# A change to a kernel

A Trainium2 kernel in Tile. Each change is traced through the code before it is run; then its result is given, and at the end why.

## The inputs

From the reference program:

~~~python
D_MODEL = 1024
BATCH = 1
SEQ = 512
DEPTH = 2
DEC_BATCH = 8
DEC_SEQ = 1
PAST_LEN = 1024
PAGE_SIZE = 128
N_A_LAYERS = DEPTH // 2
N_B_LAYERS = DEPTH - N_A_LAYERS
HG_HEADS = 8
HG_DK = D_MODEL // HG_HEADS
HG_DV = D_MODEL // HG_HEADS
HG_CHUNK = 64
N_Q_HEADS = 16
N_KV_HEADS = 4
GROUP = N_Q_HEADS // N_KV_HEADS
HEAD_DIM = D_MODEL // N_Q_HEADS
WINDOW = 128
D_FF = 4 * D_MODEL
ROPE_THETA = 10000.0
EPS = 1e-6
ATTN_SCALE = 1.0 / math.sqrt(HEAD_DIM)
kernel_name = "yoco_hgrn2_swa_sink_decoder_step"
F32 = jnp.float32
_drawn_inputs = setup_inputs
def setup_inputs(seed: int = 0) -> dict:
    key = jax.random.key(seed)
    ks = jax.random.split(key, 32)
    n = lambda k, shape, s: jax.random.normal(k, shape, dtype=F32) * s
    D = D_MODEL
    return {
        "x_prompt": n(ks[0], (BATCH, SEQ, D), 1.0),
        "x_sample": n(ks[1], (DEC_BATCH, DEC_SEQ, D), 1.0),
        "c_prompt": n(ks[2], (BATCH, D), 1.0),
        "c_sample": n(ks[3], (DEC_BATCH, D), 1.0),
        "state_hgrn": n(ks[4], (N_A_LAYERS, DEC_BATCH, HG_HEADS, HG_DK, HG_DV), 0.3),
        "cache_k": n(ks[5], (DEC_BATCH, WINDOW, N_KV_HEADS, HEAD_DIM), 1.0),
        "cache_v": n(ks[6], (DEC_BATCH, WINDOW, N_KV_HEADS, HEAD_DIM), 1.0),
        "w_ada": n(ks[7], (DEPTH, D, 6 * D), 0.5 * D ** -0.5),
        "b_ada": n(ks[8], (DEPTH, 6 * D), 0.02),
        "norm1_g": 1.0 + n(ks[9], (DEPTH, D), 0.02),
        "norm2_g": 1.0 + n(ks[10], (DEPTH, D), 0.02),
        "hg_w_in": n(ks[11], (N_A_LAYERS, D, 4 * D), D ** -0.5),
        "hg_w_out": n(ks[12], (N_A_LAYERS, D, D), D ** -0.5),
        "hg_lower_bounds": n(ks[13], (N_A_LAYERS, D), 0.1),
        "hg_gn_g": 1.0 + n(ks[14], (N_A_LAYERS, HG_DV), 0.02),
        "kv_w_ada": n(ks[15], (D, 2 * D), 0.5 * D ** -0.5),
        "kv_b_ada": n(ks[16], (2 * D,), 0.02),
        "kv_norm_g": 1.0 + n(ks[17], (D,), 0.02),
        "w_kv": n(ks[18], (D, 2 * N_KV_HEADS * HEAD_DIM), D ** -0.5),
        "k_norm_g": 1.0 + n(ks[19], (HEAD_DIM,), 0.02),
        "w_q": n(ks[20], (N_B_LAYERS, D, N_Q_HEADS * HEAD_DIM), D ** -0.5),
        "q_norm_g": 1.0 + n(ks[21], (N_B_LAYERS, HEAD_DIM), 0.02),
        "sinks": n(ks[22], (N_B_LAYERS, N_Q_HEADS), 0.5),
        "w_o": n(ks[23], (N_B_LAYERS, N_Q_HEADS * HEAD_DIM, D), (N_Q_HEADS * HEAD_DIM) ** -0.5),
        "w_up": n(ks[24], (DEPTH, D, D_FF), D ** -0.5),
        "w_down": n(ks[25], (DEPTH, D_FF, D), D_FF ** -0.5),
    }
def setup_inputs(seed=0):
    import zlib
    import numpy as np
    out = dict(_drawn_inputs(seed))
    spreads = {}
    factors = {'norm1_g': 2.794,
     'norm2_g': 4.55,
     'hg_gn_g': 8.0,
     'kv_norm_g': 8.929,
     'k_norm_g': 7.855,
     'q_norm_g': 64.0,
     'sinks': 64.0,
     'kv_b_ada': 2.837}
    for name, (base, spread) in spreads.items():
        noise = np.random.default_rng([zlib.crc32(name.encode()), seed]).standard_normal(out[name].shape)
        drawn = base * np.exp(spread * noise) if base else spread * noise
        out[name] = __import__('jax').numpy.asarray(drawn.astype(out[name].dtype))
    for name, factor in factors.items():
        out[name] = (out[name] * factor).astype(out[name].dtype)
    return out
~~~

## The kernel

This version passes the check below. Parts that the changes do not touch are left out, as marked.

~~~python
from contextlib import ExitStack
import concourse.bass as bass
import concourse.tile as tile
from concourse import mybir
from concourse.masks import make_identity
from concourse._compat import with_exitstack
F32 = mybir.dt.float32
F32R = mybir.dt.float32r
U32 = mybir.dt.uint32
AF = mybir.ActivationFunctionType
ALU = mybir.AluOpType
AX = mybir.AxisListType
P = 128
D = 1024
KT = D // P
L = 512
NS = 8
T = L + NS
HEADS = 8
NB = L // P
FF = 4096
NQ, NKV, HD = 16, 4, 64
GROUP = NQ // NKV
EPS = 1e-6
LEVELS = (1, 2, 4, 8, 16)
WB = 3
TCARGS = dict(schedule_with_timeline_sim=True)
HALVES = ((0, 256), (256, 520))
SH1, SC1, G1, SH2, SC2, G2 = range(6)
KVSH, KVSC = 12, 13
def _ap(base, offset, dims):
    return bass.AP(base.tensor, base.offset + offset, [list(base.ap[0])] + [list(d) for d in dims])
@with_exitstack
def yoco_kernel(ctx: ExitStack, tc: tile.TileContext, I, O, dbg=None):
    nc = tc.nc
    pe, dve, act, pool, sp = nc.tensor, nc.vector, nc.scalar, nc.gpsimd, nc.sync
    def open_pool(stack, name, bufs=1, psum=False, side=None):
        if psum:
            return stack.enter_context(tc.tile_pool(name=name, bufs=bufs, space=bass.MemoryType.PSUM))
        return stack.enter_context(tc.tile_pool(name=name, bufs=bufs, side=side))
# ... lines 41 to 45 left out
    def bank(tag):
        return banks[tag].tile([P, 512], F32, name=f"ps_{tag}")
    def ps():
        return bank("c")
    def ps1():
        return bank("e")
    def dump(name, ap):
        if dbg is not None and name in dbg:
            sp.dma_start(out=dbg[name], in_=ap)
    ident = cst.tile([P, P], F32, name="ident")
    make_identity(nc, ident)
    ones = cst.tile([P, P], F32, name="ones")
    pool.memset(ones, 1.0)
    X = cst.tile([P, KT, T], F32, name="X")
    A = cst.tile([P, 2, KT, T], F32R, name="A")
    MOD = cst.tile([P, 14, KT, 9], F32, name="MOD")
    cT = cst.tile([P, 3, KT, 32], F32, name="cT")
    BT = cst.tile([P, 112], F32, name="BT")
    GT = cst.tile([P, 49], F32, name="GT")
    lbt = cst.tile([P, 2, KT], F32, name="lbt")
    acc = cst.tile([P, 5 * P], F32, name="acc")
    pool.memset(acc[:, T:], 0.0)
    pool.memset(cT, 0.0)
    snks = cst.tile([P, 2], F32, name="snks")
    pool.memset(snks, 0.0)
    expo = cst.tile([P, 8], F32, name="expo")
# ... lines 72 to 74 left out
    KVN = GT[:, 32:40]
    GN = GT[:, 48:49]
    def bc(ap, axis, n):
        a = ap.unsqueeze(axis)
        s = list(a.shape)
        s[axis] = n
        return a.broadcast_to(s)
    def ada_load(vec, half):
        if vec < 12:
            src = I["w_ada"][vec // 6, :, (vec % 6) * D + half * 512:(vec % 6) * D + half * 512 + 512]
        else:
            src = I["kv_w_ada"][:, (vec - 12) * D + half * 512:(vec - 12) * D + half * 512 + 512]
        src = src.rearrange("(r k p) f -> r p k f", p=P, k=4)
        for r in range(2):
            wt = adas["p"].tile([P, 4, 512], F32, name=adas.get("n", "adaw"))
            sp.dma_start(out=wt, in_=src[r])
            yield wt
    def ada(slices, wts=None, wait=False):
        acc_ps = bank("d" if wts else "e")
        n = len(slices)
        for i, (vec, half) in enumerate(slices):
            for r, wt in enumerate(wts or ada_load(vec, half)):
                for kk in range(4):
                    pe.matmul(acc_ps[32 * kk:32 * kk + 32, :], cT[:, i, 4 * r + kk, :], wt[:, kk, :],
                              start=(i == 0 and r == 0), stop=(i == n - 1 and r == 1))
            if i < n - 1 or wait:
                yield
        sb = acc[:, 0:512] if wts else tmp.tile([P, 512], F32, name="adasb", bufs=1, tag="dg")
        act.copy(sb, acc_ps)
        tp = ps1()
        for t in range(4):
            pe.transpose(out=tp[:, t * P:(t + 1) * P], in_=sb[:, t * P:(t + 1) * P], identity=ident)
        red = tmp.tile([P, 4, 27], F32, name="adared", bufs=1)[:, :, 0:9 * n]
        dve.tensor_reduce(red, tp.rearrange("p (t g j) -> p t j g", t=4, g=4)[:, :, 0:9 * n, :], axis=AX.X, op=ALU.add)
        for i, (vec, half) in enumerate(slices):
            ks = slice(half * 4, half * 4 + 4)
            b = BT[:, vec * 8 + half * 4:vec * 8 + half * 4 + 4]
            dst = MOD[:, vec, ks, :]
            dve.tensor_tensor(dst, red[:, :, 9 * i:9 * i + 9], bc(b, 2, 9), ALU.add)
            g = {SC1: N1[0], SC2: N2[0], 6 + SC1: N1[1], 6 + SC2: N2[1], KVSC: KVN}.get(vec)
            if g is not None:
                dve.scalar_tensor_tensor(dst, dst, 1.0, bc(g[:, ks], 2, 9), ALU.add, ALU.mult)
        yield
    def ada_steps(*vecs, wait=False):
        slices = [(v, h) for v in vecs for h in range(2)]
        return [it for i in range(0, len(slices), 3) for it in [ada(slices[i:i + 3], None, wait)] * (len(slices[i:i + 3]) + wait)]
    def square_acc(j, h):
        a, b = HALVES[h]
        if j == 0:
            act.activation(acc[:, a:b], X[:, 0, a:b], AF.Square)
        else:
            sq = tmp.tile([P, 264], F32, name="sq", tag="t")
            act.activation(sq[:, 0:b - a], X[:, j, a:b], AF.Square)
            dve.tensor_tensor(acc[:, a:b], acc[:, a:b], sq[:, 0:b - a], ALU.add)
    def rstd_bcast(h):
        a, b = HALVES[h]
        t0, nt = ((0, 2), (2, 3))[h]
        pm = ps()
        for t in range(nt):
            pe.matmul(pm[:, t:t + 1], acc[:, (t0 + t) * P:(t0 + t + 1) * P], ones[:, 0:1], start=True, stop=True)
        return rstd_from(pm[:, 0:nt], h)
    def rstd_from(sums, h):
        nt = sums.shape[1]
        a, b = HALVES[h]
        rs = tmp.tile([P, 2, 3], F32, name="rs", bufs=2)
        dve.tensor_scalar(rs[:, 0, 0:nt], sums, 1.0 / D, EPS, ALU.mult, ALU.add)
        pool.tensor_tensor(rs[:, 1, 0:nt], rs[:, 0, 0:nt], expo[:, 0:nt], ALU.pow)
        dg = tmp.tile([P, 4, P], F32, name="dg", bufs=1, tag="dg")
        dve.tensor_tensor(dg[:, 0:nt], bc(ident, 1, nt), bc(rs[:, 1, 0:nt], 2, P), ALU.mult)
        rb = ps()
        pe.matmul(rb[:, 0:b - a], ones, dg.rearrange("p a b -> p (a b)")[:, 0:b - a], start=True, stop=True)
        return rb[:, 0:b - a]
    def split_into(dst_hi, dst_lo, src, lo_eng=None):
        act.copy(dst_hi, src)
        (lo_eng or dve).tensor_tensor(dst_lo, src, dst_hi.bitcast(F32), ALU.subtract)
    def modulate(A, rb, h, va, vb, js=range(KT), pooled=True):
        a = HALVES[h][0]
        for j in js:
            t = tmp.tile([P, 264], F32, name="h0", tag="t")[:, 0:256]
            dve.scalar_tensor_tensor(t, X[:, j, a:a + 256], MOD[:, va, j, 8:9], rb[:, 0:256], ALU.mult, ALU.mult)
            hi, lo = A[:, 0, j, a:a + 256], A[:, 1, j, a:a + 256]
            if pooled and (h == 0 or j % 2):
                act.activation(t, t, AF.Identity, bias=MOD[:, vb, j, 8:9])
                split_into(hi, lo, t, pool)
            else:
                act.activation(hi, t, AF.Identity, bias=MOD[:, vb, j, 8:9])
                dve.scalar_tensor_tensor(lo, t, MOD[:, vb, j, 8:9], hi.bitcast(F32), ALU.add, ALU.subtract)
            if h and j == js[0]:
                ks = slice(js[0], js[-1] + 1)
                hs = tmp.tile([P, KT, NS], F32, name="hs", bufs=1)[:, ks]
                dve.tensor_tensor(hs, X[:, ks, L:T], MOD[:, va, ks, 0:NS], ALU.mult)
                dve.tensor_tensor(hs, hs, bc(rb[:, 256:264], 1, len(js)), ALU.mult)
                dve.tensor_tensor(hs, hs, MOD[:, vb, ks, 0:NS], ALU.add)
                split_into(A[:, 0, ks, L:T], A[:, 1, ks, L:T], hs)
    def norm_modulate(h, va, vb):
        modulate(A, rstd_bcast(h), h, va, vb)
    def load_w(src, raw=None):
        nk, cols = src.shape[0] // P, src.shape[1]
        raw = (wp.tile([P, 2048], F32, name="wraw") if raw is None else raw)[:, 0:nk * cols].rearrange("p (k f) -> p k f", k=nk)
        sp.dma_start(out=raw, in_=src.rearrange("(k p) f -> p k f", p=P))
        return raw
    def split_w(raw, lo_eng=None, w=None):
        nk, cols = raw.shape[1], raw.shape[2]
        if w is None:
            w = wp.tile([P, 2, 1024], F32R, name="wsp", bufs=WB)[:, :, 0:nk * cols]
        w = w.rearrange("p s (k f) -> p s k f", k=nk)
        split_into(w[:, 0], w[:, 1], raw, lo_eng)
        return w
    def mm_half(w, A, h, k0=0):
        a, b = HALVES[h]
        nk = w.shape[2]
        m = bank("ab"[h])
        for k in range(nk):
            for wi, ai in ((0, 0), (0, 1), (1, 0)):
                pe.matmul(m[:, 0:b - a], w[:, wi, k, :], A[:, ai, k0 + k, a:b],
                          start=(k == 0 and wi == 0 and ai == 0), stop=(k == nk - 1 and wi == 1))
        return m[:, 0:b - a]
    def residual(m, j, h, vg):
        a = HALVES[h][0]
        xv = X[:, j, a:a + 256]
        dve.scalar_tensor_tensor(xv, m[:, 0:256], MOD[:, vg, j, 8:9], xv, ALU.mult, ALU.add)
        if h:
            t = tmp.tile([P, NS], F32, name="xst")
            dve.tensor_tensor(t, m[:, 256:264], MOD[:, vg, j, 0:NS], ALU.mult)
            dve.tensor_tensor(X[:, j, L:T], X[:, j, L:T], t, ALU.add)
    def project(wsrc, A, vg, k0=0, nk=KT, fs=range(KT), by_half=False, lo_eng=None, after=None, done=None, ws=None, swap=False):
        for hs in (((0,), (1,)) if by_half else ((1, 0) if swap else (0, 1),)):
            raw = {}
            for j in fs:
                if ws:
                    w = ws[j]
                else:
                    if j // 2 not in raw:
                        cols = [f for f in fs if f // 2 == j // 2]
                        raw[j // 2] = load_w(wsrc[k0 * P:(k0 + nk) * P, cols[0] * P:(cols[-1] + 1) * P]), cols[0]
                    r, f0 = raw[j // 2]
# ... lines 211 to 217 left out
    def mlp(l, ups, fill, after, done=None, wide=None):
        U = {}
        def up_tile(u, j, h, w):
            a, b = HALVES[h]
            m = mm_half(w, A, h)
            r = tmp.tile([P, 264], F32, name="rl", bufs=2)[:, 0:b - a]
            act.activation(r, m, AF.Relu)
            dve.tensor_tensor(r, r, r, ALU.mult)
            split_into(u[:, 0, j, a:b], u[:, 1, j, a:b], r)
        def up_chunk(c):
            u = ups[c % 2].tile([P, 2, KT, T], F32R, name="u")
# ... lines 229 to 234 left out
            for g in groups:
                for h in range(2):
                    for j in g:
                        if j // 2 not in raw:
                            raw[j // 2] = load_w(wsrc[:, (j // 2) * 256:(j // 2 + 1) * 256])
                        if h == 0:
                            w[j] = split_w(raw[j // 2][:, :, (j % 2) * P:(j % 2 + 1) * P],
                                           pool if c == 0 and j < 5 else None, w0[:, j] if c == 0 and j < w0.shape[1] else None)
                        up_tile(u, j, h, w[j])
                for _ in range(-(-len(fill) // (9 - 3 * (c - 1) - g[0] // 3 if c else 10 + (g[0]==0)))):
                    next(fill.pop(0))
            U[c] = u
        def down_chunk(c):
            project(I["w_down"][l, c * D:(c + 1) * D, :], U.pop(c), 6 * l + G2, by_half=(c == 3 and l == 0), swap=(c == 3 and l == 1),
                    after=after if c == 3 else None, done=done if c == 3 else None)
        up_chunk(0)
        for c in range(1, 4):
# ... lines 252 to 254 left out
    with ExitStack() as st:
        sup = open_pool(st, "sup")
        adas["p"] = open_pool(st, "adaS", 8)
        C = sup.tile([72, P], F32, name="C")
        sp.dma_start(out=C[0:64, :], in_=I["c_sample"].rearrange("j (k p) -> (j k) p", p=P))
        sp.dma_start(out=C[64:72, :], in_=I["c_prompt"].rearrange("j (k p) -> (j k) p", p=P))
        xs = sup.tile([NS, D], F32, name="xs")
        xt = sup.tile([P, NB, D], F32, name="xt")
# ... lines 263 to 265 left out
        BR = sup.tile([112, P], F32, name="BR")
        GR = sup.tile([49, P], F32, name="GR")
# ... lines 268 to 277 left out
        sig = sup.tile([72, P], F32, name="sig")
        act.activation(sig, C, AF.Sigmoid)
        dve.tensor_tensor(sig, sig, C, ALU.mult)
        p0 = ps()
        pe.transpose(out=p0[:, 0:72], in_=sig, identity=ident[0:72, 0:72])
        for i in range(3):
            dve.tensor_copy(cT[:, i, :, 9 * i:9 * i + 9], p0[:, 0:72].rearrange("p (j k) -> p k j", k=KT))
        p1 = ps()
        pe.transpose(out=p1[:, 0:112], in_=BR, identity=ident[0:112, 0:112])
        pe.transpose(out=p1[:, 112:161], in_=GR, identity=ident[0:49, 0:49])
        dve.tensor_copy(BT, p1[:, 0:112])
        dve.tensor_copy(GT, p1[:, 112:161])
        sums = sup.tile([P, 5], F32, name="sums")
        dve.memset(sums, 0.0)
        for n in range(5):
            src = xt[:, n, :] if n < NB else xs
            sq = A[0:src.shape[0], 0].rearrange("p k t -> p (k t)")[:, 0:D]
            act.activation(sq, src, AF.Square, accum_out=sums[0:src.shape[0], n:n + 1])
        for j in range(KT):
            pj = bank("ab"[j % 2])
            for n in range(NB):
                pe.transpose(out=pj[:, n * P:(n + 1) * P], in_=xt[:, n, j * P:(j + 1) * P], identity=ident)
            dve.tensor_copy(X[:, j, 0:L], pj)
        p2 = ps()
        for j in range(KT):
            pe.transpose(out=p2[:, j * NS:(j + 1) * NS], in_=xs[:, j * P:(j + 1) * P], identity=ident[0:NS, 0:NS])
# ... lines 304 to 311 left out
        lm = sup.tile([P, 4, KT], F32, name="lm")
# ... lines 313 to 317 left out
        dve.tensor_tensor(lbt[:, 0], lm[:, 3], lm[:, 3], ALU.subtract)
        dve.tensor_scalar(lbt[:, 1], lbt[:, 0], -1.0, 1.0, ALU.mult, ALU.add)
    dump("X0", X)
    with ExitStack() as st:
        hg = open_pool(st, "hg")
        hg2 = open_pool(st, "hg2", 2)
        adas["p"] = open_pool(st, "adaA", 2)
        o32 = hg.tile([P, HEADS, T], F32, name="o32")
        masks = hg.tile([P, 1 + len(LEVELS), 32], F32, name="masks")
        sp.dma_start(out=masks, in_=I["hg_masks"].rearrange("l s t -> s l t"))
        masks_u = masks.bitcast(U32)
        for b4 in range(4):
            sp.dma_start(out=snks[32 * b4:32 * b4 + 8, :], in_=I["sinks"][0].rearrange("(v r) -> r v", r=8))
        dlt = hg.tile([P, 12], F32, name="dlt")
        sp.dma_start(out=dlt, in_=I["hg_delta"])
        smps = [(hg.tile([P, 2, 2, 4, 16], F32, name=f"skv{i}"), hg.tile([P, 2, 32], F32, name=f"sq{i}")) for i in range(2)]
# ... lines 334 to 336 left out
        kTs = [hg.tile([P, P], F32R, name=f"skT{i}") for i in range(2)]
        for t in kTs:
            pool.memset(t.bitcast(F32), 0.0)
        fss = [hg.tile([P, 2, NS], F32, name=f"fs{i}") for i in range(2)]
        atts = [hg.tile([P, NB, P], F32, name=f"att{i}") for i in range(2)]
# ... lines 342 to 344 left out
        def proj(grp, head, act_A):
            if first and grp < 2:
                w = split_w(first.pop(0))
            else:
                w = split_w(load_w(win[:, grp * D + head * P:grp * D + (head + 1) * P]))
            for h in range(2):
                yield HALVES[h], mm_half(w, act_A, h)
        def proj_head(hd, out):
            KQ = hg2.tile([P, 2, T], F32, name="KQ")
            E = hg2.tile([P, 2, T], F32, name="E")
            V = hg2.tile([P, T], F32, name="V")
            pool.memset(E[:, 0, 0:L], 1.0)
            for (a, b), m in proj(1, hd, A):
                s = hg2.tile([P, 264], F32, name="sg")[:, 0:b - a]
                act.activation(s, m, AF.Sigmoid)
                act.activation(E[:, 1, a:b], s, AF.Identity, scale=lbt[:, 1, hd:hd + 1], bias=lbt[:, 0, hd:hd + 1])
                act.activation(KQ[:, 0, a:b], E[:, 1, a:b], AF.Identity, scale=-1.0, bias=ones[:, 0:1])
                yield
            for (a, b), m in proj(0, hd, A):
                s = hg2.tile([P, 264], F32, name="sg")[:, 0:b - a]
                act.activation(s, m, AF.Sigmoid)
                dve.tensor_tensor(KQ[:, 1, a:b], m, s, ALU.mult)
                yield
            for (a, b), m in proj(2, hd, A):
                act.copy(V[:, a:b], m)
                if a == 0:
                    yield
            i, (skv, sq), fs = hd % 2, smps[hd // 2 % 2], fss[hd // 2 % 2]
            sh = hg2.tile([P, 2, NS], F32R, name="sh")
            for z, src in enumerate((KQ[:, 0, L:T], V[:, L:T])):
                hi = sh[:, z].bitcast(F32)
                g = skv[:, z, i, :, 0:NS]
                pool.tensor_copy(sh[:, z], src)
                pool.tensor_copy((g[:, 0:2], g[:, 0::2])[z], bc(hi, 1, 2))
                pool.tensor_tensor((g[:, 2:4], g[:, 1::2])[z], bc(src, 1, 2), bc(hi, 1, 2), ALU.subtract)
            pool.tensor_copy(sq[:, i, 0:NS], KQ[:, 1, L:T])
            pool.tensor_copy(fs[:, i, :], E[:, 1, L:T])
            out[hd] = KQ, E, V
            yield
        def gram(lhs, rhs, g):
            for c in range(NB):
                for r in range(0, P, 32):
                    sl = slice(c * P + r, c * P + r + 32)
                    pe.matmul(g[r:r + 32, c * 32:(c + 1) * 32], lhs[:, sl], rhs[:, sl], start=True, stop=True)
            return g[:, 0:NB * 32].rearrange("p (c t) -> p c t", c=NB)
        def scan_head(h, KQ, E, V):
            att = atts[h % 2]
            diag = hg2.tile([P, NB, 32], F32, name="diag")
            vT = bank("d")
            for c in range(NB):
                pe.transpose(out=vT[:, c * P:(c + 1) * P], in_=V[:, c * P:(c + 1) * P], identity=ident)
            vts = hg2.tile([P, L], F32, name="vts", bufs=1)
            act.copy(vts, vT)
            g = gram(KQ[:, 0, :], KQ[:, 1, :], ps())
            dve.tensor_tensor(diag, g, bc(masks[:, 0], 1, NB), ALU.mult)
            big = {}
            for li, m in enumerate((1, 2, 4, 8, 16, 32, 64)):
                nb = L // (2 * m)
                dims = [[2 * m, nb], [T + m, 2], [1, m]]
                QK = hg2.tile([P, L], F32, name="QK", bufs=3)
                dve.tensor_tensor(_ap(QK, 0, [[2 * m, nb], [m, 2], [1, m]]), _ap(KQ, 0, dims), _ap(E, 0, dims), ALU.mult)
                tot = _ap(E, T + 2 * m - 1, [[2 * m, nb], [-m, 2], [0, m]])
                dve.tensor_tensor(_ap(E, 0, dims), _ap(E, 0, dims), tot, ALU.mult)
                if m <= 16:
                    if m in (1, 4, 16):
                        yield
                        pair = ps()
                    g = gram(QK, QK, pair[:, li % 2 * P:])
                    dve.copy_predicated(diag, bc(masks_u[:, 1 + li, :], 1, NB), g)
                else:
                    big[m] = QK
            g = ps()
            for c in range(NB):
                q = big[64][:, c * P:(c + 1) * P]
                pe.matmul(g[0:64, c * 64:(c + 1) * 64], q[:, 0:64], q[:, 64:128], start=True, stop=True)
            for c in range(NB):
                for b in range(2):
                    q = big[32][:, c * P + 64 * b:c * P + 64 * b + 64]
                    pe.matmul(g[64 * b:64 * b + 32, 256 + c * 32:256 + (c + 1) * 32], q[:, 0:32], q[:, 32:64],
                              start=True, stop=True)
            act.copy(att[0:64, :, 64:128], g[0:64, 0:256].rearrange("p (c t) -> p c t", c=NB))
            for b in range(2):
                act.copy(att[64 * b:64 * b + 32, :, 64 * b + 32:64 * b + 64],
                         g[64 * b:64 * b + 32, 256:384].rearrange("p (c t) -> p c t", c=NB))
            for r in range(0, P, 32):
                act.copy(att[r:r + 32, :, r:r + 32], diag[r:r + 32])
            dve.tensor_tensor(KQ[:, :, 0:L], KQ[:, :, 0:L], E[:, :, 0:L], ALU.mult)
            yield
            kT = bank("d")
            for c in range(NB):
                pe.transpose(out=kT[:, c * P:(c + 1) * P], in_=KQ[:, 0, c * P:(c + 1) * P], identity=ident)
            kts = hg2.tile([P, L], F32, name="kts", bufs=1)
            act.copy(kts, kT)
            yield
            kv = bank("d")
            for c in range(NB):
                pe.matmul(kv[:, c * P:(c + 1) * P], kts[:, c * P:(c + 1) * P], vts[:, c * P:(c + 1) * P],
                          start=True, stop=True)
            S = hg2.tile([P, NB, P], F32, name="S", bufs=1)
            act.copy(S[:, 0], kv[:, 0:P])
            for c in range(1, NB):
                dve.scalar_tensor_tensor(S[:, c], S[:, c - 1], E[:, 1, c * P + P - 1:c * P + P], kv[:, c * P:(c + 1) * P],
                                         ALU.mult, ALU.add)
            d = sp.dma_start(out=O["hg_p"][0, 0, h], in_=S[:, NB - 1])
            with tc.issue_after(d.ins):
                for cache, out in (("cache_k", "k_s"), ("cache_v", "v_s")):
                    sp.dma_start(out=O[out][h, 0:P - 1].rearrange("j h d -> (j h d)").rearrange("(r c) -> r c", r=16),
                                 in_=I[cache][h, 1:P].rearrange("j h d -> (j h d)").rearrange("(r c) -> r c", r=16))
            yield
            po = ps()
            for c in range(NB):
                cs = slice(c * P, (c + 1) * P)
                pe.matmul(po[:, cs], att[:, c, :], vts[:, cs], start=True, stop=(c == 0))
                if c:
                    pe.matmul(po[:, cs], KQ[:, 1, cs], S[:, c - 1], start=False, stop=True)
            sq = hg2.tile([P, NB, P], F32, name="osq", bufs=1)
            ms = hg2.tile([P, NB], F32, name="oms")
            for c in range(NB):
                act.activation(sq[:, c], po[:, c * P:(c + 1) * P], AF.Square, accum_out=ms[:, c:c + 1])
            dve.tensor_scalar(ms, ms, 1.0 / P, EPS, ALU.mult, ALU.add)
            pool.tensor_tensor(ms, ms, expo[:, 0:NB], ALU.pow)
            dve.tensor_tensor(sq, po.rearrange("p (c v) -> p c v", c=NB), bc(ms, 2, P), ALU.mult)
            yield
            pt = bank("d")
            for c in range(NB):
                pe.transpose(out=pt[:, c * P:(c + 1) * P], in_=sq[:, c, :], identity=ident)
            act.activation(o32[:, h, 0:L], pt, AF.Copy, scale=GN)
            yield
        def sample_pair(p):
            (skv, sq), fs = smps[p % 2], fss[p % 2]
            S = hg.tile([P, 2, NS, P], F32, name="Ss")
            for i in range(2):
                sp.dma_start(out=S[:, i], in_=I["state_hgrn"][0, :, 2 * p + i].rearrange("b d v -> d b v"))
                for b in range(NS):
                    act.activation(S[:, i, b], S[:, i, b], AF.Copy, scale=fs[:, i, b:b + 1])
            tp = ps1()
            for z in range(2):
                pe.transpose(out=tp[:, z * P:(z + 1) * P], in_=skv[:, z].rearrange("p i g b -> p (i g b)"), identity=ident)
            for i in range(2):
                act.copy(kTs[i][64 * i:64 * i + 64], tp[64 * i:64 * i + 64, 0:P])
            vx = hg2.tile([P, NS, P], F32R, name="vx", bufs=1)
            for b in range(NS):
                act.activation(vx[:, b], tp[:, P:2 * P], AF.Copy, scale=dlt[:, b:b + 1])
            for i in range(2):
                for b in range(2):
                    yield
                    kv = ps1()
                    pe.matmul(kv, kTs[i], vx[:, 4 * b:4 * b + 4, :], start=True, stop=True)
                    sv = S[:, i, 4 * b:4 * b + 4, :]
                    dve.tensor_tensor(sv, sv, kv.rearrange("p (b v) -> p b v", b=4), ALU.add)
                sp.dma_start(out=O["hg_s"][0, :, 2 * p + i].rearrange("b d v -> d b v"), in_=S[:, i])
            yield
            po = ps1()
            for i in range(2):
                for b in range(2):
                    r = 64 * i + 32 * b
                    pe.matmul(po[r:r + 32, :], sq[:, i, :], S[:, i, 4 * b:4 * b + 4, :], start=True, stop=True)
            oo = hg2.tile([P, 4, P], F32, name="oo", bufs=1)
            dve.tensor_tensor(oo, po.rearrange("p (b v) -> p b v", b=4), bc(dlt[:, 8:12], 2, P), ALU.mult)
            od = hg2.tile([P, P], F32, name="od", bufs=1)
            dve.tensor_reduce(od, oo.rearrange("p b v -> p v b"), axis=AX.X, op=ALU.add)
            osq = hg2.tile([P, P], F32, name="odq", bufs=1)
            ms = hg2.tile([P, 1], F32, name="odm")
            act.activation(osq, od, AF.Square, accum_out=ms)
            dve.tensor_scalar(ms, ms, 1.0 / P, EPS, ALU.mult, ALU.add)
            pool.tensor_tensor(ms, ms, expo[:, 0:1], ALU.pow)
            act.activation(od, od, AF.Copy, scale=ms)
            yield
            pt = ps1()
            pe.transpose(out=pt[:, 0:P], in_=od, identity=ident)
            act.activation(o32[:, 2 * p:2 * p + 2, L:T].rearrange("p i (c r) -> p i c r", c=2),
                           _ap(pt, 0, [[64, 2], [36, 2], [1, 4]]), AF.Copy, scale=GN)
            yield
        def gates(heads):
            for hd in heads:
                for (a, b), m in proj(3, hd, A):
                    s = hg2.tile([P, 264], F32, name="sg")[:, 0:b - a]
                    act.activation(s, m, AF.Sigmoid)
                    dve.tensor_tensor(s, m, s, ALU.mult)
                    pool.tensor_tensor(o32[:, hd, a:b], o32[:, hd, a:b], s, ALU.mult)
                    yield
        ready = {}
        for _ in proj_head(0, ready):
            pass
        fillA = ada_steps(G1, SH2, SC2, wait=True)
        pairs = [sample_pair(p) for p in range(4)]
        at_chain = {}
        for k, c in enumerate((0, 2, 4, 5, 14, 16, 18, 19)):
            at_chain[c] = fillA[k]
        for p, c in enumerate((7, 20, 30, 42)):
            for k in range(7):
                at_chain[c + k] = pairs[p]
        with tc.manual_schedule(engines={mybir.EngineType.PE}):
            scans, chain = [], 0
            for hd in range(HEADS):
                dense = proj_head(hd + 1, ready) if hd < HEADS - 1 else gates(range(6))
                scans.append(scan_head(hd, *ready.pop(hd)))
                for _ in dense:
                    for sc in list(scans):
                        if next(sc, 0) == 0:
                            scans.remove(sc)
                    if chain in at_chain:
                        next(at_chain.pop(chain), None)
                    chain += 1
            for sc in scans:
                for _ in sc:
                    pass
            for c in sorted(at_chain):
                next(at_chain[c], None)
        for _ in gates((6, 7)):
            pass
        dump("o32", o32)
        for j in range(HEADS):
            split_into(A[:, 0, j, :], A[:, 1, j, :], o32[:, j, :])
        project(I["hg_w_out"][0], A, G1, by_half=True, after=square_acc, done=lambda h: norm_modulate(h, SC2, SH2))
    dump("X1", X)
    rbs = acc[:, 0:T]
    stR = ctx.enter_context(ExitStack())
# ... lines 563 to 568 left out
    rope = kvp.tile([P, 2, 5, HD], F32, name="rope")
    gkq = kvp.tile([P, 2, HD], F32, name="gkq")
    Kt = kvp.tile([P, 5, NKV, HD], F32, name="Kt")
    Vt = kvp.tile([P, 5, NKV, HD], F32, name="Vt")
    wkv = []
    def load_kv():
# ... lines 575 to 578 left out
        w_all = upA.tile([P, 2, KT, T], F32R, name="u").rearrange("p a b c -> p (a b c)")
        for half in range(2):
            raw = load_w(I["w_kv"][:, half * 256:(half + 1) * 256], adas["p"].tile([P, 2048], F32, name="adaw"))
# ... lines 582 to 584 left out
            wkv.append([w[:, :, k, :] for k in range(KT)])
            yield
    loader = load_kv()
    def square_and_load(j, h):
        square_acc(j, h)
        if (j, h) in ((2, 0), (5, 0)):
            next(loader)
    def kv_norm(h):
        a, b = HALVES[h]
        rb = rstd_bcast(h)
        act.copy(rbs[:, a:b], rb)
        modulate(A, rb, h, KVSC, KVSH)
    with ExitStack() as st:
# ... lines 598 to 600 left out
        mlp(0, (upA, upB), fill, square_and_load, kv_norm, lambda: upB.tile([P, 2, KT, T], F32R, name='u').rearrange('p a b c -> p (a b c)')[:, 0:8192].rearrange('p (j s f) -> p j s f', j=4, s=2))
        adas.update(p=wp, n="wraw")
    dump("X2", X)
    A2 = upB.tile([P, 2, KT, T], F32R, name="u")
    with ExitStack() as st:
        H2 = HD // 2
        def head_rms(src, nr, tag):
            s3 = src.rearrange("p (h d) -> p h d", d=HD)
            sq = kvp2.tile([P, 256], F32, name="hsq", bufs=1)
            sqv = sq[0:nr].rearrange("p (h d) -> p h d", d=HD)
            act.activation(sqv, s3, AF.Square)
            ms = kvp2.tile([P, 4], F32, name=tag, bufs=4)
            m = ms[0:nr]
            dve.tensor_reduce(m, sqv, axis=AX.X, op=ALU.add)
            dve.tensor_scalar(m, m, HD * EPS, None, ALU.add)
            pool.tensor_tensor(m, m, expo[0:nr, 0:4], ALU.pow)
            return m
        def rotate(src, nr, n, dst):
            s3 = src.rearrange("p (h d) -> p h d", d=HD)
            sw = kvp2.tile([P, 256], F32, name="hsw", bufs=1)[0:nr]
            dve.tensor_tensor(sw.rearrange("p (h c d) -> p h c d", c=2, d=H2),
                              _ap(src, H2, [[HD, 4], [-H2, 2], [1, H2]]),
                              bc(rope[0:nr, 1, n].rearrange("p (c d) -> p c d", c=2), 1, 4), ALU.mult)
            dve.tensor_tensor(dst, s3, bc(rope[0:nr, 0, n], 1, 4), ALU.mult)
            pool.tensor_tensor(dst, dst, sw.rearrange("p (h d) -> p h d", d=HD), ALU.add)
        def load_tok_w(src):
            raw = load_w(src)
            ws = [split_w(raw[:, 4 * q:4 * q + 4]) for q in range(2)]
            return [ws[k // 4][:, :, k % 4, :] for k in range(KT)]
        def tok_proj(A, w, n):
            nr = P if n < NB else NS
            cs = slice(n * P, n * P + nr)
            m = bank("a")
            for k in range(KT):
                for ai, wi in ((0, 0), (0, 1), (1, 0)):
                    pe.matmul(m[0:nr, 0:256], A[:, ai, k, cs], w[k][:, wi, :],
                              start=(k == 0 and ai == 0 and wi == 0), stop=(k == KT - 1 and ai == 1))
            return m[0:nr, 0:256]
        def keys_values(n, half):
            nr = P if n < NB else NS
            m = tok_proj(A, wkv[half], n)
            if half:
                act.copy(Vt[0:nr, n], m.rearrange("p (h d) -> p h d", d=HD))
                return
            rs = head_rms(m, nr, "krs")
            kn = kvp2.tile([P, NKV, HD], F32, name="qt")[0:nr]
            dve.tensor_tensor(kn, m.rearrange("p (h d) -> p h d", d=HD), bc(rs, 2, HD), ALU.mult)
            pool.tensor_tensor(kn, kn, bc(gkq[0:nr, 0], 1, NKV), ALU.mult)
            rotate(kn.rearrange("p h d -> p (h d)"), nr, n, Kt[0:nr, n])
        for n, half in ((0, 0), (1, 0), (0, 1), (1, 1)):
# ... lines 651 to 663 left out
        g = gkq[:, 1]
        pool.tensor_tensor(rope[:, 0], rope[:, 0], bc(g, 1, 5), ALU.mult)
        for z in range(2):
            sv = rope[:, 1, :, z * H2:(z + 1) * H2]
            pool.tensor_tensor(sv, sv, bc(g[:, (1 - z) * H2:(2 - z) * H2], 1, 5), ALU.mult)
        at = open_pool(st, "at")
        at2 = open_pool(st, "at2", 2)
        amask = at.tile([P, 3, P], F32, name="amask")
        sp.dma_start(out=amask, in_=I["att_masks"].rearrange("c s t -> s c t"))
        snk = at.tile([P, 2, NQ], F32, name="snk")
        sp.dma_start(out=snk[:, 0], in_=I["sinks"][0].partition_broadcast(P))
        dve.tensor_scalar(snk[:, 1], snk[:, 0], -1.0, None, ALU.mult)
        kTs = [at.tile([P, 2, L], F32R, name=f"kT{i}") for i in range(2)]
        dV = at.tile([P, NB, NKV, HD], F32, name="dV")
        pool.tensor_tensor(dV[:, 1:NB], Vt[:, 1:NB], Vt[:, 0:NB - 1], ALU.subtract)
        def keys(kvh):
            kT = kTs[kvh % 2]
            tp = ps()
            kd = at2.tile([P, NB, 2, HD], F32, name="kd", bufs=1)
            pool.tensor_copy(kd, bc(Kt[:, 0:NB, kvh], 2, 2))
            for n in range(NB):
                pe.transpose(out=tp[:, n * P:(n + 1) * P], in_=kd[:, n].rearrange("p a d -> p (a d)"), identity=ident)
            split_into(kT[:, 0], kT[:, 1], tp)
        def queries(kvh, n, w):
            m = tok_proj(A2, w, n)
            rs = head_rms(m, P, "qrs")
            qt = kvp2.tile([P, GROUP, HD], F32, name="qt")
            rotate(m, P, n, qt)
            return rs, qt
        def scores(kvh, n, rs, qt):
            kT = kTs[kvh % 2]
            tp = ps()
            for hp in range(2):
                pe.transpose(out=tp[:, hp * P:(hp + 1) * P], in_=qt[:, 2 * hp:2 * hp + 2].rearrange("p a d -> p (a d)"),
                             identity=ident)
            qT = at2.tile([P, 2, 256], F32R, name="qT")
            split_into(qT[:, 0], qT[:, 1], tp[:, 0:256])
            sc = at2.tile([P, GROUP, P], F32, name="sc", bufs=4)
            k0 = max(0, n - 1) * P
            wd = (n + 1) * P - k0
            gvs = [bank("b")[:, 0:2 * wd].rearrange("p (e t) -> p e t", e=2) for _ in range(2)]
            for hp in range(2):
                for i, (qi, ki) in enumerate(((0, 0), (0, 1), (1, 0))):
                    for e in range(2):
                        r = slice(64 * e, 64 * e + 64)
                        pe.matmul(gvs[e][:, hp], qT[r, qi, hp * P:(hp + 1) * P], kT[r, ki, k0:k0 + wd],
                                  start=(i == 0), stop=(i == 2))
            for e, gv in enumerate(gvs):
                sv = sc[:, e::2, :]
                if n:
                    act.copy(sv, gv[:, :, P:2 * P])
                    dve.copy_predicated(sv, bc(amask[:, 0].bitcast(U32), 1, 2), gv[:, :, 0:P])
                else:
                    dve.tensor_tensor(sv, gv, bc(amask[:, 2], 1, 2), ALU.add)
            hs = slice(GROUP * kvh, GROUP * (kvh + 1))
            mx = at2.tile([P, 3, GROUP], F32, name="mx", bufs=3)
# ... lines 720 to 722 left out
            for h in range(GROUP):
                act.activation(sc[:, h], sc[:, h], AF.Exp, scale=rs[:, h:h + 1], bias=mx[:, 0, h:h + 1],
                               accum_out=mx[:, 2, h:h + 1])
            dve.tensor_tensor(mx[:, 1], snk[:, 0, hs], mx[:, 0], ALU.add)
            act.activation(mx[:, 1], mx[:, 1], AF.Exp)
            dve.tensor_tensor(mx[:, 2], mx[:, 2], mx[:, 1], ALU.add)
            dve.reciprocal(mx[:, 2], mx[:, 2])
            pool.tensor_tensor(sc, sc, bc(mx[:, 2], 2, P), ALU.mult)
            return sc
        def values(kvh, n, sc):
            pt = ps()
            for h in range(GROUP):
                pe.transpose(out=pt[:, h * P:(h + 1) * P], in_=sc[:, h], identity=ident)
            ptv = pt.rearrange("p (h t) -> p h t", h=GROUP)
            pc = at2.tile([P, 2, GROUP, P], F32, name="pc")
            dve.tensor_tensor(pc[:, 1], ptv, bc(amask[:, 1], 1, GROUP), ALU.mult)
            if n:
                act.copy(pc[:, 0], ptv)
            po = bank("d")
            for b in ((0, 1) if n else (1,)):
                for e in range(2):
                    v = (Vt if b == 0 or n == 0 else dV)[:, n - 1 + b, kvh, :]
                    pe.matmul(po[64 * e:64 * e + 64, 0:256], v, pc[:, b, e::2, :],
                              start=(b == 0 or n == 0), stop=(b == 1))
# ... lines 747 to 749 left out
        qz = at.tile([P, NS, 32], F32, name="qz")
        pool.memset(qz, 0.0)
        def sample_attention(kvp, qs):
            hs = slice(2 * kvp, 2 * kvp + 2)
            def window(cache):
                dst = at.tile([P, NS, P], F32, name="win")
                sp.dma_start(out=dst.rearrange("p b (h d) -> p b h d", h=2),
                             in_=I[cache].rearrange("b j h d -> j b h d")[:, :, hs])
                return dst
            Ks = window("cache_k")
            tp = ps1()
            for g in range(GROUP):
                pe.transpose(out=tp[:, g * NS:(g + 1) * NS], in_=qs[:, g].rearrange("p c d -> p (c d)"),
# ... lines 763 to 767 left out
            kn = at2.tile([P, NS], F32, name="kn")
            act.copy(kn, tp[:, 32:40])
            kcT = []
            for bq in range(2):
                kT = ps1()
                for b4 in range(4):
                    pe.transpose(out=kT[:, b4 * P:(b4 + 1) * P], in_=Ks[:, 4 * bq + b4, :], identity=ident)
                kcT.append(at2.tile([P, 4, P], F32, name="ssc", bufs=3))
# ... lines 776 to 778 left out
            sp.dma_start(out=Vs[0:1], in_=Vt[0:NS, 4, hs].rearrange("p h d -> p (h d)"))
            g = ps1()
            for b in range(NS):
                b4, bq = b % 4, b // 4
                pe.matmul(g[32 * b4:32 * b4 + 32, bq * P:(bq + 1) * P], qz[:, b, :], kcT[bq][:, b4, :],
                          start=True, stop=True)
            sc = at2.tile([P, 4, P], F32, name="ssc", bufs=3)[:, 0:2]
            act.copy(sc, g[:, 0:2 * P].rearrange("p (s t) -> p s t", s=2))
            mx = at2.tile([P, 4, 2], F32, name="smx")
# ... lines 788 to 793 left out
            for h in range(2):
                act.activation(sc[:, h], sc[:, h], AF.Exp, bias=mx[:, 1, h:h + 1],
                               accum_out=mx[:, 3, h:h + 1])
            dve.tensor_tensor(mx[:, 3], mx[:, 3], mx[:, 2], ALU.add)
            dve.reciprocal(mx[:, 3], mx[:, 3])
            dve.tensor_tensor(sc, sc, bc(mx[:, 3], 2, P), ALU.mult)
            pt = ps1()
            for h in range(2):
                pe.transpose(out=pt[:, h * P:(h + 1) * P], in_=sc[:, h], identity=ident)
            pts = at2.tile([P, 4, P], F32, name="ssc", bufs=3)[:, 0:2]
            act.copy(pts, pt[:, 0:2 * P].rearrange("p (s t) -> p s t", s=2))
            po = ps1()
            pov = po[:, 0:32].rearrange("p (f b) -> p f b", b=NS)
            for b in range(NS):
                for c in range(2):
                    col = 32 * (b % 4) + 4 * c
                    for e in range(2):
                        pe.matmul(pov[64 * e:64 * e + 64, 2 * c:2 * c + 2, b], Vs[:, b, c * HD:(c + 1) * HD],
                                  pts[:, b // 4, col + e:col + 4:2], start=True, stop=True)
            fs = slice(4 * kvp, 4 * kvp + 4)
            split_into(A[:, 0, fs, L:T], A[:, 1, fs, L:T], pov)
        def sample_queries(kvh, w, qs):
            m = tok_proj(A2, w, 4)
            rs = head_rms(m, NS, "qrs")
            t = kvp2.tile([P, GROUP, HD], F32, name="qt")[0:NS]
            rotate(m, NS, 4, t)
            pool.tensor_tensor(qs[:, :, kvh % 2, :], t, bc(rs, 2, HD), ALU.mult)
        wo = I["w_o"][0]
        wo2 = []
# ... lines 823 to 825 left out
        for i in range(len(steps) + 4):
# ... lines 827 to 830 left out
            if i < len(steps):
                kvh, n = steps[i]
                if n == 0:
                    w = load_tok_w(I["w_q"][0, :, kvh * 256:(kvh + 1) * 256])
                    keys(kvh)
                    if kvh % 2 == 0:
                        qs = at.tile([NS, GROUP, 2, HD], F32, name="qs")
# ... lines 838 to 842 left out
            if len(steps) <= i < len(steps) + 4:
                c = i - len(steps)
                if not wo2:
                    w_all = upB.tile([P, 2, KT, T], F32R, name="u").rearrange("p a b c -> p (a b c)")
# ... lines 847 to 860 left out
    with ExitStack() as st:
# ... lines 862 to 865 left out
        def store(j, h):
            t = ps()
            y = yp.tile([P, 2, P], F32, name="y")
            for n in range(2):
                pe.transpose(out=t[:, n * P:(n + 1) * P], in_=X[:, j, (2 * h + n) * P:(2 * h + n + 1) * P], identity=ident)
            act.copy(y, t[:, 0:256].rearrange("p (n f) -> p n f", n=2))
            sp.dma_start(out=ypr[:, 2 * h:2 * h + 2, j * P:(j + 1) * P], in_=y)
            if h:
                pe.transpose(out=t[0:NS, 256:384], in_=X[:, j, L:T], identity=ident)
                ys = yp.tile([NS, P], F32, name="ys")
                act.copy(ys, t[0:NS, 256:384])
                sp.dma_start(out=ysr[:, j * P:(j + 1) * P], in_=ys)
        mlp(1, (upA, upB), [], store, wide=lambda: open_pool(st, 'wide').tile([P, 3, 2, 1024], F32R, name='wide'))
_INS = ['x_prompt', 'x_sample', 'c_prompt', 'c_sample', 'state_hgrn', 'cache_k', 'cache_v',
# ... lines 880 to 882 left out
_OUTS = [('y_p', (1, 512, 1024)), ('y_s', (8, 1, 1024)), ('hg_p', (1, 1, 8, 128, 128)),
# ... lines 884 to 904 left out
def kernel(**inputs):
# ... lines 906 to 912 left out
    data = {n: _np.ascontiguousarray(inputs[n]) for n in _INS}
    data.update(_constants())
    for name, a in data.items():
        arrays[f"in_{name}_dram"] = a
        I[name] = nc.dram_tensor(f"in_{name}_dram", a.shape, _mybir.dt.from_np(a.dtype), kind="ExternalInput").ap()
    for name, shape in _OUTS:
        O[name] = nc.dram_tensor(f"out_{name}_dram", shape, F32, kind="ExternalOutput").ap()
# ... lines 920 to 924 left out
~~~

## The check

Each version is built for the chip and then run in the instruction-level simulator with its race detector on. The run must end, and the outputs must be finite and agree with the reference within bounds. A version can fail by a data race, a semaphore race, a deadlock, NaN or inf, wrong values, a read of memory that it has not written, or a refusal by the build. The simulator fills memory that was never written with NaN and refuses most reads of bytes that still belong to an earlier tile. Tile gives a tile its slot at its first write; tiles of one tag take their slots in the order in which the code first writes them, while other ready work may be reordered; a deadlock over slots is found when the kernel is built.

## Change 1, to the kernel above

~~~diff
--- before.py
+++ after.py
@@ -401,18 +401,18 @@
             for li, m in enumerate((1, 2, 4, 8, 16, 32, 64)):
                 nb = L // (2 * m)
                 dims = [[2 * m, nb], [T + m, 2], [1, m]]
-                QK = hg2.tile([P, L], F32, name="QK", bufs=3)
+                QK = hg2.tile([P, L], F32, name="QK", bufs=4)
                 dve.tensor_tensor(_ap(QK, 0, [[2 * m, nb], [m, 2], [1, m]]), _ap(KQ, 0, dims), _ap(E, 0, dims), ALU.mult)
                 tot = _ap(E, T + 2 * m - 1, [[2 * m, nb], [-m, 2], [0, m]])
                 dve.tensor_tensor(_ap(E, 0, dims), _ap(E, 0, dims), tot, ALU.mult)
-                if m <= 16:
-                    if m in (1, 4, 16):
-                        yield
-                        pair = ps()
-                    g = gram(QK, QK, pair[:, li % 2 * P:])
-                    dve.copy_predicated(diag, bc(masks_u[:, 1 + li, :], 1, NB), g)
-                else:
-                    big[m] = QK
+                big[m] = QK
+                if m in (2, 8, 64):
+                    yield
+                    pair = ps()
+                    lis = {2: (0, 1), 8: (2, 3), 64: (4,)}[m]
+                    grams = [gram(big[1 << i], big[1 << i], pair[:, i % 2 * P:]) for i in lis]
+                    for i, g in zip(lis, grams):
+                        dve.copy_predicated(diag, bc(masks_u[:, 1 + i, :], 1, NB), g)
             g = ps()
             for c in range(NB):
                 q = big[64][:, c * P:(c + 1) * P]
@@ -475,8 +475,6 @@
             S = hg.tile([P, 2, NS, P], F32, name="Ss")
             for i in range(2):
                 sp.dma_start(out=S[:, i], in_=I["state_hgrn"][0, :, 2 * p + i].rearrange("b d v -> d b v"))
-                for b in range(NS):
-                    act.activation(S[:, i, b], S[:, i, b], AF.Copy, scale=fs[:, i, b:b + 1])
             tp = ps1()
             for z in range(2):
                 pe.transpose(out=tp[:, z * P:(z + 1) * P], in_=skv[:, z].rearrange("p i g b -> p (i g b)"), identity=ident)
@@ -490,8 +488,9 @@
                     yield
                     kv = ps1()
                     pe.matmul(kv, kTs[i], vx[:, 4 * b:4 * b + 4, :], start=True, stop=True)
-                    sv = S[:, i, 4 * b:4 * b + 4, :]
-                    dve.tensor_tensor(sv, sv, kv.rearrange("p (b v) -> p b v", b=4), ALU.add)
+                    for j in range(4 * b, 4 * b + 4):
+                        dve.scalar_tensor_tensor(S[:, i, j], S[:, i, j], fs[:, i, j:j + 1],
+                                                 kv[:, (j - 4 * b) * P:(j - 4 * b + 1) * P], ALU.mult, ALU.add)
                 sp.dma_start(out=O["hg_s"][0, :, 2 * p + i].rearrange("b d v -> d b v"), in_=S[:, i])
             yield
             po = ps1()
@@ -510,7 +509,7 @@
             pool.tensor_tensor(ms, ms, expo[:, 0:1], ALU.pow)
             act.activation(od, od, AF.Copy, scale=ms)
             yield
-            pt = ps1()
+            pt = bank("d")
             pe.transpose(out=pt[:, 0:P], in_=od, identity=ident)
             act.activation(o32[:, 2 * p:2 * p + 2, L:T].rearrange("p i (c r) -> p i c r", c=2),
                            _ap(pt, 0, [[64, 2], [36, 2], [1, 4]]), AF.Copy, scale=GN)
@@ -529,10 +528,10 @@
         fillA = ada_steps(G1, SH2, SC2, wait=True)
         pairs = [sample_pair(p) for p in range(4)]
         at_chain = {}
-        for k, c in enumerate((0, 2, 4, 5, 14, 16, 18, 19)):
+        for k, c in enumerate((0, 2, 4, 5, 13, 15, 17, 18)):
             at_chain[c] = fillA[k]
-        for p, c in enumerate((7, 20, 30, 42)):
-            for k in range(7):
+        for p, c in enumerate((7, 21, 30, 42)):
+            for k in (0, 1, 2, 3, 4, 5, 9):
                 at_chain[c + k] = pairs[p]
         with tc.manual_schedule(engines={mybir.EngineType.PE}):
             scans, chain = [], 0
~~~

### Trace

1. The hunks, in order.
 - `QK` goes from `bufs=3` to `bufs=4` in `hg2`, +2048 bytes per partition. Every QK now goes into `big`. Grams run in batches at m = 2, 8, 64, writing a `pair` tile from bank tag "c".
 - `sample_pair` loses its 16 ACT scalings of `S` by `fs`.
 - The add of `kv` becomes four `scalar_tensor_tensor` calls per kv tile, reading `S`, `fs` and a PSUM slice.
 - The last `pt` moves from tag "e" to tag "d".
 - The `at_chain` keys change: fill steps at 13, 15, 17, 18; pairs at 7, 21, 30, 42 with offsets (0,1,2,3,4,5,9).

2. Gram indices. At m=2, `lis=(0,1)` gives `big[1]` and `big[2]`, pair columns 0:128 and 128:256, masks 1 and 2. At m=8, `(2,3)` gives `big[4]` and `big[8]`, masks 3 and 4. At m=64, `(4,)` gives `big[16]`, columns 0:128, mask 5. These are the level-to-mask pairings of the old loop. Each matmul is its own start/stop group, so clearing the bank's bits for a second gram leaves finished data intact, as the Trainium skill's PSUM page states that bits, not data, are cleared. The values hold.

3. Does four-slot rotation block the manually ordered PE? QK1 and QK2 take slots 0 and 1, and their grams follow the first yield. QK4 and QK8 take 2 and 3, with their grams after the second. QK16, QK32, QK64 take 0, 1, 2; slots 0 and 1 were last read by grams already emitted. Three are live across the third yield. A head's scan reaches its fourth segment at its fourth dense trip, and each dense run for heads 0 to 6 has six trips, so the next head's QKs come later. No cycle arises from QK.

4. Is there space? Printed phase tiles in bytes: cst 61356; hg 33456; hg2 after the change 47656; adaA 16384; wsp 24576. Sum 183428. With two `wraw` slots (16384) it is 199812, and `tmp` with three "t" slots adds about 8160, giving 207972 against about 212,800. The slot counts of `wp` and `tmp` stand in left-out lines, so this total cannot be finished. Nothing printed shows an overflow.

5. Operands of the new DVE instruction: `S[:, i, j]` SBUF [128,128], scalar `fs[:, i, j:j+1]` SBUF [128,1], `kv[...]` PSUM [128,128]. There is one PSUM tensor input, which the PSUM page allows. For b=1, j runs 4..7 and the kv slices start at 0, 128, 256, 384. Algebra: S*fs + kv, the same update as before. The store of `S[:, i]` follows all eight writes of that i.

6. `fs` is now read later. Is it overwritten first? Each `proj_head` has six yields, two for grp 1, two for grp 0, one for grp 2 and one final; `fs` for head hd+1 is written before chain 6*hd+5. Head 1 lands before chain 5, head 3 before 17, head 5 before 29, head 7 before 41; the pairs start at 7, 21, 30, 42. `fss[0]` is rewritten by head 4 before chain 23, while pair 0 reads it through 11. `fss[1]` is rewritten by head 6 before chain 35, while pair 1 reads it through 25. The same spans cover `skv` and `sq`, whose last read is at c+5. This closes by the chain numbers.

7. Tag "e" against the second fill group: it opens its accumulator at 13 and finishes at 18. Pair 0 takes its `po` at 12 and its last step at 16, now on "d", so it asks for no "e" tile in between. Each "d" tile in a scan is evacuated in its own segment, and scans run before the chained call, so "d" has no held tile there.

8. The dictionary keys. `sample_pair` needs seven `next` calls: setup; four kv steps; the `po` through `od` step; and the one that writes `o32[:, 2*p:2*p+2, L:T]`. Filling by hand:
 - Pair 0: 7,8,9,10,11,12,16.
 - Pair 1: 21,22,23,24,25,26,30.
 - Pair 2: 30,31,32,33,34,35,39.
 - Pair 3: 42,43,44,45,46,47,51.
 - Fill: 0,2,4,5,13,15,17,18, all distinct from these.
 Key 30 occurs twice. `at_chain[c + k] = pairs[p]` first stores pair 1 at 30, then pair 2 replaces it at c=30, k=0.

9. Does anything else advance pair 1? The main loop does one `next(at_chain.pop(chain), None)` per chain, and the tail loops only over surviving keys. Chains run 0..41 for heads 0 to 6 and 42..53 for the twelve gate yields, so every key is consumed and the tail is empty. Pair 1 receives six calls and stops at the yield after `act.activation(od, od, AF.Copy, scale=ms)`. Its transpose and its write of `o32[:, 2:4, L:T]` are never emitted.

10. Who else writes those bytes? The printed writers of `o32` are `scan_head` (columns 0:L), `sample_pair` (columns L:T) and `gates`, which reads before writing. For heads 2 and 3, columns 512:520 have no printed producer. Lines 334 to 336 and 342 to 344 are left out, so an initialisation there cannot be excluded; it would turn the failure into wrong values. `gates(range(6))` reaches head 2, h=1, with `pool.tensor_tensor(o32[:, hd, a:b], o32[:, hd, a:b], s, ALU.mult)` over a:b = 256:520, which includes the eight unwritten columns. `hg` opens after the `sup` stack closes, so the bytes are either untouched or left from an earlier tile.

11. Weighing: the QK batching, the new DVE update and the bank move hold on the printed lines; space is unfinished. The lost seventh step of pair 1 is fixed at trace time and independent of scheduling. The forecast is that the Pool multiply for head 2 reads `o32` sample columns that were never written, ahead of any output comparison. NaN spreading or finite wrong values are the lesser alternatives.

Verdict before the run: it reads memory that it has not written, or goes out of bounds (chance of passing: 3 in 100).

### Result

The version read memory that it had not written, or went out of bounds.

~~~text
RuntimeError: Attempt to read data for sbuf tensor o32_406 (id: 62) accessed memory that's potentially conflicting with
  - xt_110 (line 262, id: 20)
~~~

## Trying a fix

Steps 8 and 9 found it: o32_406 (id 62) is read where pair 1 never wrote, over bytes of xt_110 (id 20, line 262). The repair must give pair 1's seventh call its own key. Starting pair 2 at 31 does so; no other pair collides.

~~~diff
--- before.py
+++ after.py
@@ -531,5 +531,5 @@
         for k, c in enumerate((0, 2, 4, 5, 13, 15, 17, 18)):
             at_chain[c] = fillA[k]
-        for p, c in enumerate((7, 21, 30, 42)):
+        for p, c in enumerate((7, 21, 31, 42)):
             for k in (0, 1, 2, 3, 4, 5, 9):
                 at_chain[c + k] = pairs[p]
~~~

Pair 1 keeps 21 to 26 and 30; pair 2 takes 31 to 36 and 40; pair 3 keeps 42 to 47 and 51. All 28 pair keys and eight fill keys are distinct. Pair 2 ends before the gates start at 42, and nothing rewrites `fss[0]` after head 5. Only key 40's "d" tile has a new place, as isolated as key 16's. The remaining risk is a numeric or slot fault that the first read hid. Chance of passing: 92 in 100.

The patched version passed the check.

The pass confirms that distinct keys cure the fault; the patched version was not run on a chip. No line of the change is given up; pair 2 runs one chain later. Starting pair 1 at 20 (keys 20 to 25 and 29) would also separate them. "Only key 40's "d" tile has a new place" is false: pair 1's tile at 30 was not emitted before. The other hunks were not run alone.

## Why change 1 failed

The deciding rule is in the code: assigning to an existing key replaces the entry there, so the generator stored before loses that one call and keeps its calls at other keys. Before the change, starts 7, 20, 30 and 42 with `range(7)` gave runs of seven keys that met neither each other nor the fill keys. On a chip (not run) the multiply would take leftover bytes, and the HGRN output of heads 2 and 3 would be wrong for the samples, so the harm is real.

The trace in hindsight. The forecast was right, and steps 8 and 9 decided it by listing the keys and counting the calls; both hold, as does step 6 on the reads of `fs`. Recounted: chains run 0 to 41 and 42 to 53, the last key is 51, and the tail loop finds nothing left; the printed pool sums 61356, 33456 and 47656 also hold. Step 10 left open an initialisation in left-out lines and whether the bytes were untouched or old; the message shows them as still belonging to the earlier tile `xt`. It names no instruction, so the multiply in `gates` is the likely reader. Step 4 rested on left-out slot counts for `wp` and `tmp`; the space doubt is settled by the build reaching a run. The QK batching, the DVE update and the move to bank "d" stand in the patched version, which passed.

To carry over. When a change retimes generator steps stored in a dictionary by chain number, list every key, look for repeats, and count the `next` calls each generator receives against the calls it needs: its number of yields when its body ends in a yield, as `sample_pair` does with seven, and one more when work follows the last yield.
